# A change to a kernel

A Trainium2 kernel in raw Bass. Each change is traced through the code before it is run; then its result is given, and at the end why.

## The inputs

From the reference program:

~~~python
D_MODEL = 1024
BATCH = 1
SEQ = 1024
DEPTH = 1
CHUNK = 64
Q_BLOCK = 128
EPS = 1e-6
POOL_WIDTH = D_MODEL // 4
POOL_WINDOWS = (2, 4, 8, 16)
POOL_GROUPS = len(POOL_WINDOWS)
POOL_GROUP = POOL_WIDTH // POOL_GROUPS
GLA_WIDTH = D_MODEL // 4
GLA_HEADS = 4
GLA_HEAD_DIM = GLA_WIDTH // GLA_HEADS
GLA_GATE_RANK = 16
GLA_TAU = 16.0
FOX_WIDTH = D_MODEL - POOL_WIDTH - GLA_WIDTH
FOX_HEAD_DIM = 64
FOX_HEADS = FOX_WIDTH // FOX_HEAD_DIM
D_FF = ((-(-8 * D_MODEL // 3)) + 255) // 256 * 256
IN_SIZES = (POOL_WIDTH,
            GLA_WIDTH, GLA_WIDTH, GLA_WIDTH, GLA_WIDTH,
            GLA_GATE_RANK,
            FOX_WIDTH, FOX_WIDTH, FOX_WIDTH,
            FOX_HEADS)
IN_WIDTH = sum(IN_SIZES)
CTX_LEN = 256
GRID_W = 64
N_MIXERS = 3
N_ATTN = (DEPTH + 2) // N_MIXERS
N_FNET = (DEPTH + 1) // N_MIXERS
N_RWKV = DEPTH // N_MIXERS
NORM_EPS = 1e-6
DA_HEADS = 8
DA_HEAD_DIM = D_MODEL // DA_HEADS // 2
ROPE_BASE = 10000.0
SUBLN_EPS = 1e-5
FN_GROUPS = 8
def setup_inputs(seed=0):
    out = dict(first_inputs(seed))
    for name, value in second_inputs(seed + 1).items():
        if name != "x":
            out[name + "_2"] = value
    return out
def setup_inputs(seed=0):
    import zlib
    import numpy as np
    out = dict(_drawn_inputs(seed))
    spreads = {}
    factors = {'ln1': 3.414,
     'b_a': 3.943,
     'gla_gn': 8.0,
     'ln2': 4.226,
     'ln_f': 2.736,
     'ctx_2': 4.021,
     'c_ctx_2': 2.996,
     'norm_gain_2': 8.0,
     'ada_b_2': 3.912,
     'final_gain_2': 7.858,
     'da_lam_q_2': 8.0,
     'da_lam_k_2': 8.0,
     'da_subln_gain_2': 22.206}
    for name, (base, spread) in spreads.items():
        noise = np.random.default_rng([zlib.crc32(name.encode()), seed]).standard_normal(out[name].shape)
        drawn = base * np.exp(spread * noise) if base else spread * noise
        out[name] = jnp.asarray(drawn.astype(out[name].dtype))
    for name, factor in factors.items():
        out[name] = (out[name] * factor).astype(out[name].dtype)
    return out
~~~

## The kernel

This version passes the check below. Parts that the changes do not touch are left out, as marked.

~~~python
import math
from contextlib import ExitStack
import numpy as np
import concourse.bass as bass
from concourse import mybir
F32 = mybir.dt.float32
F32R = mybir.dt.float32r
U32 = mybir.dt.uint32
ACT = mybir.ActivationFunctionType
ALU = mybir.AluOpType
AX = mybir.AxisListType
P = 128
D = 1024
KT = D // P
SEQ = 1024
NT = SEQ // P
HALF = SEQ // 2
CTX = 256
NKEY = SEQ + CTX
NKT = NKEY // P
DH = 64
HEADS2 = 8
# ... lines 23 to 25 left out
CHUNK = 64
# ... lines 27 to 29 left out
LAMBDA_INIT = 0.8 - 0.6 * math.exp(-0.3 * 0)
# ... lines 31 to 36 stand in the diff
    def __init__(self, eng, sem, per=0, i=0):
        self.eng, self.sem, self.base, self.n, self.per = eng, sem, i * per, 0, per
    def __call__(self, ins):
        self.n += 1
        ins.then_inc(self.sem, 1)
        self.eng.wait_ge(self.sem, self.base + self.n)
    def end(self):
        assert self.n == self.per, (self.n, self.per)
class Core:
# ... lines 46 to 50 left out
        at = nc.sbuf_base
        self.wl = self.sb("w_lo", [P, 2, D], F32R)
        assert nc.sbuf_base - at == 8 * D
        self.wraw = nc.alloc_sbuf_tensor_at("w_whole", [P, 2, D], F32, offset=at)
# ... lines 55 to 61 left out
        self.ps = [self.psum[:, i * 512:(i + 1) * 512] for i in range(8)]
    def sb(self, name, shape, dt):
        return self.ctx.enter_context(self.nc.sbuf_tensor(name, shape, dt))
    def sem(self, name):
        self.sems.append(self.nc.alloc_semaphore(name))
        return self.sems[-1]
# ... lines 68 to 71 left out
class Phase:
    def __init__(self, core, name):
        self.core, self.name, self.stack = core, name, ExitStack()
# ... lines 75 to 79 left out
    def sb(self, name, shape, dt):
        return self.stack.enter_context(self.core.nc.sbuf_tensor(f"{self.name}_{name}", shape, dt))
    def sem(self, name):
# ... lines 83 to 90 stand in the diff
        self.lo = [ph.sem(f"w_lo{b}") for b in range(2)]
        self.piece_done = ph.sem("piece_done")
        self.uses = [max(bufs.count(b), 1) for b in range(2)]
    def nth(self, i, c):
        b = self.bufs[c]
# ... lines 96 to 102 stand in the diff
        else:
            final = len(self.bufs) - 1
# ... lines 105 to 119 stand in the diff
            pool.sem_inc(self.lo[b], 1)
# ... lines 121 to 130 left out
    def contract(self, pe, c, out, hi, lo, at, n, k):
        b = self.bufs[c]
        wh, wl = self.core.wh[:, b, k * P:(k + 1) * P], self.core.wl[:, b, k * P:(k + 1) * P]
        rh, rl = hi[:, k, at:at + n], lo[:, k, at:at + n]
        pe.matmul(out, wh, rh, start=(k == 0), stop=False)
        pe.matmul(out, wh, rl, start=False, stop=False)
        last = pe.matmul(out, wl, rh, start=False, stop=(k == KT - 1))
        if k == KT - 1:
            last.then_inc(self.piece_done, 1)
    def piece(self, pe, c, out, hi, lo, at, n):
        for k in range(KT):
# ... lines 142 to 174 stand in the diff
        return act.activation(self.k[r, z, :], src[r, :], ACT.Copy)
# ... lines 176 to 190 stand in the diff
        self.groups, self.width, self.gain, self.bias = groups, width, gain, bias
        self.ready = ph.sem("y_ready")
        self.turned = ph.sem("h_turned")
        self.hi = ph.sem("h_hi")
        self.lo = ph.sem("h_lo")
        self.tmp_done = ph.sem("h_tmp")
        self.tmp = ph.sb("h_tmp", [P, 2, width * P], F32) if bias else None
# ... lines 198 to 236 left out
        s_step = ph.sem("step")
# ... lines 238 to 259 left out
def norm_of_input(core):
    nc, d = core.nc, core.d
    with Phase(core, "in") as ph:
# ... lines 263 to 268 left out
        with nc.Block() as block:
# ... lines 270 to 296 left out
            @block.tensor
# ... lines 298 to 304 stand in the diff
        u = ph.sb("u", [P, 2, SEQ], F32)
# ... lines 306 to 311 left out
        fl = ph.sb("logf", [P, 2, SEQ], F32)
        one = ph.sb("one", [P, SEQ], F32)
        ws = Weights(ph, core, [0, 1, 0], [1, 3, 5], 6)
# ... lines 315 to 321 stand in the diff
                for c in range(3):
                    ws.load(sync, 0, c, d["w_in"][c, :, :])
                    if c == 1:
# ... lines 325 to 330 stand in the diff
                ws.round_hi(act, 0, 1)
                for p in range(2):
                    act.wait_ge(ws.piece_done, ws.done(0, p))
# ... lines 334 to 354 left out
                for n in range(4):
                    c, hf = n // 2, n % 2
                    act.wait_ge(s_pm, n + 1)
                    act.activation(mix[:, c, hf * HALF:(hf + 1) * HALF], ps[4 + n % 2][:, :], ACT.Copy,
                                   scale=core.cols[:, C_POOL + c:C_POOL + c + 1]).then_inc(s_pev, 1)
            @block.vector
# ... lines 361 to 381 stand in the diff
                    dve.wait_ge(s_lact, 3 * n + 3)
                    dve.tensor_scalar(dst, ps[n][:, :], core.cols[:, C_BA + pr:C_BA + pr + 1], 0.0, ALU.add, ALU.min)\
# ... lines 384 to 434 left out
def linear_attention(core, mix, la):
    nc, d, ps = core.nc, core.d, core.ps
    with Phase(core, "gla") as ph:
# ... lines 438 to 452 left out
        ws = Weights(ph, core, [0, 1] * 4, [2 * c + 1 for c in range(8)], 16)
        s_c, s_ev, s_att0 = ph.sem("consts"), ph.sem("copied"), ph.sem("att_zeroed")
# ... lines 455 to 458 left out
        chunks = lambda ap: ap.rearrange("p (n c) -> p n c", c=CHUNK)
        with nc.Block() as block:
# ... lines 461 to 569 left out
            def _(pe):
# ... lines 571 to 577 left out
                for pr in range(2):
# ... lines 579 to 621 left out
                    for n in range(2):
# ... lines 623 to 629 stand in the diff
# ... lines 630 to 633 left out
# ... lines 634 to 654 stand in the diff
        nth_pt = lambda i, h, g, kt: i * 24 + h * 12 + g * 4 + kt
        half = lambda p: slice((p % 2) * HALF, (p % 2 + 1) * HALF)
# ... lines 657 to 661 left out
# ... lines 662 to 668 stand in the diff
                        ws.load(sync, i, c, d["w_in"][11 + 3 * i + c, :, :])
            @block.gpsimd
# ... lines 671 to 676 stand in the diff
                    for slot in range(SLOTS):
                        h, qb = slot // 16, slot % 16
                        if more and slot in (0, 3, 11):
                            ws.subtract_lo(pool, i + 1, (0, 3, 11).index(slot))
                        if qb < 8:
                            n = (qb + 1) * P
                            pool.wait_ge(s["recips"], i * UNITS + h * 8 + qb + 1)
                            pool.nop(nofuse=True)
                            pool.tensor_scalar(block_of(qb)[:, 0:n], block_of(qb)[:, 0:n], rs[:, qb % 2:qb % 2 + 1], 1.0,
                                               ALU.mult, ALU.mult).then_inc(s["scaled"], 1)
                pairs(pool, body)
# ... lines 688 to 694 stand in the diff
# ... lines 695 to 702 left out
                def q_hi(n, z):
                    act.wait_ge(s["staged"], 6 * n + 2)
                    qk.round_own_q(act, st[:, 0, :], z, DH ** -0.5).then_inc(s["q_hi"], 1)
# ... lines 706 to 711 stand in the diff
                                   ACT.Copy).then_inc(s["v_hi"], 1)
                def probs(i, h, qb):
# ... lines 714 to 768 left out
# ... lines 769 to 778 stand in the diff
                    qk.rest_own_q(dve, st[:, 0, :], z, DH ** -0.5).then_inc(s["q_done"], 1)
# ... lines 780 to 800 left out
                def output(i, h, g):
                    dve.wait_ge(s["pv_done"], nth_pt(i, h, g, nkt[g] - 1) + 3)
                    r = slice(h * DH, (h + 1) * DH)
                    dve.tensor_copy(mix[r, 4 + i, g * HALF:(g + 1) * HALF], ps[O_BANK][r, :]).then_inc(s["o_read"], 1)
                def body(i, more):
                    for slot in range(SLOTS):
# ... lines 807 to 809 left out
                        if j < 8:
                            maxes(i, h, j)
                            if j:
# ... lines 813 to 822 stand in the diff
                            gate_rows(i + 1, h)
# ... lines 824 to 829 left out
# ... lines 830 to 835 stand in the diff
                    q_lo(0, z)
# ... lines 837 to 842 left out
            def _(pe):
# ... lines 844 to 869 left out
                def score(i, h, qb):
# ... lines 871 to 874 left out
                    keys = (qb + 1) * P
                    for a in range(0, keys, HALF):
# ... lines 877 to 884 stand in the diff
# ... lines 885 to 892 left out
                def times_v(i, h, g, kt):
# ... lines 894 to 901 left out
                    pe.matmul(out, v[1][:, kt, :], pt[0][:, b, c0:HALF], start=False, stop=(kt == nkt[g] - 1))\
                      .then_inc(s["pv_done"], 1)
# ... lines 904 to 909 stand in the diff
# ... lines 910 to 941 left out
    def __init__(self, ph, core, feat, w_src):
        self.core, self.feat, self.w_src = core, feat, w_src
        self.raw = ph.sb("w_raw", [P, 2, D], F32)
        self.wh = ph.sb("w_all_hi", [P, KT, D], F32R)
        self.wl = ph.sb("w_all_lo", [P, KT, D], F32R)
        self.loaded = [ph.sem(f"row_loaded{b}") for b in range(2)]
        self.fhi, self.flo, self.whi, self.wlo = (ph.sem(n) for n in ("feat_hi", "feat_lo", "row_hi", "row_lo"))
        self.mm, self.read = ph.sem("tile_mm"), ph.sem("tile_read")
# ... lines 950 to 971 left out
        ps, hh, hl = self.core.ps, self.core.hh, self.core.hl
# ... lines 973 to 1059 left out
    nc, d, ps = core.nc, core.d, core.ps
    with Phase(core, "gu") as ph:
        ws = Weights(ph, core, [0, 1], [1, 3], 4)
# ... lines 1063 to 1146 left out
        raw = ph.sb("w_raw", [P, 2, D], F32)
# ... lines 1148 to 1165 left out
        def rounds(eng, g, body, stages=()):
# ... lines 1167 to 1205 left out
                def square(t, n):
                    act.activation(sq[:, :], y[:, t, slice(0, D)], ACT.Square, accum_out=ss[:, t:t + 1]).then_inc(s_ss, 1)
                    act.wait_ge(s_ss, n)
# ... lines 1209 to 1368 left out
class FullScores:
    def __init__(self, ph, keys):
        self.q_hi = ph.sb("q_hi_twice", [P, 2, SEQ], F32R)
# ... lines 1372 to 1394 stand in the diff
class HeadWeights:
# ... lines 1396 to 1398 left out
    def __init__(self, ph, core):
        self.core = core
        self.loaded = [ph.sem(f"w_loaded{b}") for b in range(2)]
        self.hi = [ph.sem(f"w_hi{b}") for b in range(2)]
        self.lo = [ph.sem(f"w_lo{b}") for b in range(2)]
        self.piece_done = ph.sem("piece_done")
# ... lines 1405 to 1415 left out
    def round_hi(self, act, h, c):
        b = self.BUF[c]
        act.wait_ge(self.loaded[b], self.nth(h, c) * 16 + 16)
        act.activation(self.core.wh[:, b, :], self.core.wraw[:, b, :], ACT.Copy).then_inc(self.hi[b], 1)
# ... lines 1420 to 1427 left out
    def contract(self, pe, c, out, hi, lo, at, n, k):
        b = self.BUF[c]
        wh, wl = self.core.wh[:, b, k * P:(k + 1) * P], self.core.wl[:, b, k * P:(k + 1) * P]
        rh, rl = hi[:, k, at:at + n], lo[:, k, at:at + n]
        pe.matmul(out, wh, rh, start=(k == 0), stop=False)
        pe.matmul(out, wh, rl, start=False, stop=False)
        last = pe.matmul(out, wl, rh, start=False, stop=(k == KT - 1))
        if k == KT - 1:
            last.then_inc(self.piece_done, 1)
def differential_attention(core, hc):
    nc, d, ps = core.nc, core.d, core.ps
    STEPS = 2 * NKT
    TILE = "qqkkkzz"
    FROM = (0, 1, 1, 0, 2, 0, 1)
    BANK = (1, 2, 1, 2, 1, 6, 7)
    V_FROM, V_BANK = (2, 0, 1), (6, 7, 6)
    CONTEXT = 2
    TURN_BANK, O_BANK, SS_BANK, VT_BANK = (7, 6), (0, 3), (4, 7), (5, 4, 6)
    VT = ((0, 4), (4, 4), (8, 2))
    def spread(units, slots):
        share, spent, out = sum(u[2] for u in units) / slots, 0.0, [[] for _ in range(slots)]
        for p, k, c in units:
            out[min(int(spent / share), slots - 1)].append((p, k))
# ... lines 1451 to 1460 stand in the diff
        qk = FullScores(ph, NKEY)
        v = [ph.sb(n, [P, NKT, P], F32R) for n in ("v_hi", "v_lo")]
        zs = ph.sb("silu_z", [P, SEQ], F32)
        pr = ph.sb("probs", [P, 8, NKEY], F32)
# ... lines 1465 to 1467 left out
        rc = ph.sb("rope_cos", [P, HALF], F32)
# ... lines 1469 to 1477 left out
        ws = HeadWeights(ph, core)
# ... lines 1479 to 1483 left out
        def heads(eng, scores, values, next_v=lambda h: None):
# ... lines 1485 to 1492 left out
        with nc.Block() as block:
# ... lines 1494 to 1565 left out
                pool.sem_inc(s["scaled"], 2)
# ... lines 1567 to 1577 left out
            def _(act):
                act.sem_inc(s["prob0"], 1)
# ... lines 1580 to 1596 stand in the diff
                    act.wait_ge(ws.piece_done, ws.v_done(h, j))
# ... lines 1598 to 1600 left out
                def v_hi(h, j):
                    at, n = VT[j]
                    act.wait_ge(s["v_turned"], 3 * h + j + 1)
                    act.activation(v[0][:, at:at + n, :], ps[VT_BANK[j]][:, 0:n * P].rearrange("p (t m) -> p t m", t=n),
                                   ACT.Copy).then_inc(s["v_hi"], 1)
# ... lines 1606 to 1616 stand in the diff
                    act.wait_ge(s["ss_done"], 2 * h + g + 1)
# ... lines 1618 to 1621 left out
                def prob(h, qb, z):
                    u = h * 8 + qb
                    act.wait_ge(s[f"max{z}"], u + 1)
                    if z == 0:
                        act.wait_ge(s["pt_turned"], STEPS * h + NKT * (qb // 4) + NKT)
                    else:
                        act.wait_ge(s["comb"], u + 1)
                    dst = pr[:, qb, :] if z == 0 else p1[:, :]
                    act.activation(dst, core.psum[:, 1536 * z:1536 * z + NKEY], ACT.Exp, bias=nm[:, qb % 2, z:z + 1],
                                   accum_out=rs[:, qb % 2, z:z + 1]).then_inc(s[f"prob{z}"], 1)
# ... lines 1632 to 1635 left out
                def silu_z(h, j):
                    o = slice(j * HALF, (j + 1) * HALF)
                    act.wait_ge(s["z_copied"], 2 * h + j + 1)
# ... lines 1639 to 1659 stand in the diff
                    act.wait_ge(s["pt_turned"], STEPS * (h + 1) + n + 1)
                    act.wait_ge(s["pv_done"], STEPS * h + n + 1)
                    act.activation(pt[0][:, b, :], ps[TURN_BANK[b]][:, :], ACT.Copy).then_inc(s["pt_hi"], 1)
# ... lines 1663 to 1679 stand in the diff
                    hi(h, 0)
                    for n in range(STEPS):
# ... lines 1682 to 1684 left out
                            next_head(h + 1, n)
# ... lines 1686 to 1694 stand in the diff
                    ws.round_hi(act, h, "v")
# ... lines 1696 to 1699 left out
# ... lines 1700 to 1714 stand in the diff
# ... lines 1715 to 1719 left out
                def terms(h, j):
# ... lines 1721 to 1741 stand in the diff
                    dve.wait_ge(s["v_hi"], 3 * h + j + 1)
# ... lines 1743 to 1768 left out
                def gated(h, g):
# ... lines 1770 to 1775 left out
# ... lines 1776 to 1791 stand in the diff
                def scores(h, tail, more):
# ... lines 1793 to 1813 left out
# ... lines 1814 to 1823 stand in the diff
            def _(pe):
# ... lines 1825 to 1854 left out
                def turn_v(h, j):
# ... lines 1856 to 1860 left out
                    last.then_inc(s["v_turned"], 1)
# ... lines 1862 to 1868 stand in the diff
# ... lines 1869 to 1900 left out
                def scores(h, tail, more):
                    for slot in range(16):
# ... lines 1903 to 1905 left out
                        for p, k in (z_and_v if more else z_alone)[slot]:
                            if p < 7:
                                contract(h, p, k)
# ... lines 1909 to 1917 stand in the diff
                            turn(h, n + 1, more)
                        if n:
                            times_v(h, n)
                        if more:
                            for p, k in chunks[n]:
                                contract(h + 1, p, k)
                            if n in (16, 17):
                                if n == 17:
                                    pe.wait_ge(s["ln"], 2 * h + 2)
# ... lines 1927 to 1933 stand in the diff
# ... lines 1934 to 1945 left out
    nc, d, ps = core.nc, core.d, core.ps
# ... lines 1947 to 1953 left out
        s_f = [ph.sem(f"feat{k}") for k in range(KT)]
# ... lines 1955 to 2010 left out
def program(nc, d):
    with ExitStack() as ctx:
        core = Core(nc, ctx, d)
        modulation(core)
        norm_of_input(core)
# ... lines 2016 to 2028 stand in the diff
            hid = mlp.enter_context(nc.sbuf_tensor("hid", [P, FT, SEQ], F32))
            gate_and_up(core, hid)
            down(core, hid)
        with ExitStack() as second:
            hc = [second.enter_context(nc.sbuf_tensor(n, [P, KT, CTX], F32R)) for n in ("hc_hi", "hc_lo")]
            context_norm(core, hc)
            differential_attention(core, hc)
        with ExitStack() as last:
            feat = last.enter_context(nc.sbuf_tensor("feat", [P, KT, SEQ], F32))
# ... lines 2038 to 2054 left out
    same = (p[:, None] // CHUNK == p[None, :] // CHUNK) & (p[:, None] <= p[None, :])
# ... lines 2056 to 2118 left out
~~~

## The check

Each version is built for the chip and then run in the instruction-level simulator with its race detector on. The run must end, and the outputs must be finite and agree with the reference within bounds. A version can fail by a data race, a semaphore race, a deadlock, NaN or inf, wrong values, a read of memory that it has not written, or a refusal by the build. The simulator fills memory that was never written with NaN and refuses most reads of bytes that still belong to an earlier tile. The race detector takes semaphore waits and drains, with what follows from them, as order. Queue order serves between TensorE's matmuls and transposes, except in the row-tile case below; on another engine it does not order a compute instruction's write after an earlier compute instruction's read, whatever the distance. It also counts as data races, when nothing orders them, two engines on one PSUM bank and 32-partition quadrant, reads included; two matmuls from different row tiles of one tiling mode into one bank and quadrant; and two Pool instructions in which different Q7 cores both read or both write the same 16 partitions, the cores being counted from each operand's start partition. A wait on an engine's compute instruction covers its earlier compute instructions. Most reads of SBUF or PSUM bytes last written under another tensor's name are refused, padding included.

## Change 1, to the kernel above

~~~diff
--- before.py
+++ after.py
@@ -31,6 +31,7 @@
 NEG = -2.0 ** 120
 C_LN1, C_LN2, C_NG, C_POOL, C_BA, C_GN, C_ADA, C_SUB, C_BF = 0, 8, 16, 24, 26, 28, 30, 54, 55
 NCOLS = 56
+GATE_ROWS = (0, 8, 32, 40, 64, 72, 96, 104)
 K_ID, K_BLK, K_NEG, K_INVC, K_INVW, K_SEL = 0, 128, 256, 384, 416, 418
 NK = 426
 class Steps:
@@ -83,8 +84,9 @@
         return self.core.sem(f"{self.name}_{name}")
 class Weights:
     def __init__(self, ph, core, bufs, last, pieces, raws=2):
-        self.raw = ph.sb("w_raw", [P, raws, D], F32)
-        self.raw_of = [b % raws for b in range(2)]
+        self.in_place = raws == 0
+        self.raw = core.wraw if self.in_place else ph.sb("w_raw", [P, raws, D], F32)
+        self.raw_of = [b % max(raws, 1) if raws else b for b in range(2)]
         self.core, self.bufs, self.last, self.pieces = core, bufs, last, pieces
         self.loaded = [ph.sem(f"w_loaded{b}") for b in range(2)]
         self.hi = [ph.sem(f"w_hi{b}") for b in range(2)]
@@ -96,7 +98,9 @@
         return i * self.uses[b] + self.bufs[:c].count(b)
     def load(self, sync, i, c, src):
         b = self.bufs[c]
-        if self.raw.shape[1] == 2:
+        if self.in_place:
+            self.wait_free(sync, i, c)
+        elif self.raw.shape[1] == 2:
             sync.wait_ge(self.lo[b], self.nth(i, c) + 1)
         elif c:
             sync.wait_ge(self.lo[self.bufs[c - 1]], self.nth(i, c - 1) + 2)
@@ -105,15 +109,19 @@
             before = self.bufs[final]
             sync.wait_ge(self.lo[before], self.nth(i, final) + 2 - self.uses[before])
         sync.dma_start(self.raw[:, self.raw_of[b], :], src).then_inc(self.loaded[b], 16)
+    def wait_free(self, eng, i, c):
+        b = self.bufs[c]
+        before = [x for x in range(c) if self.bufs[x] == b]
+        if before:
+            eng.wait_ge(self.piece_done, (i + 1) * self.pieces + self.last[before[-1]] + 1)
+        else:
+            final = [x for x in range(len(self.bufs)) if self.bufs[x] == b][-1]
+            eng.wait_ge(self.piece_done, i * self.pieces + self.last[final] + 1)
     def round_hi(self, act, i, c):
         b = self.bufs[c]
         act.wait_ge(self.loaded[b], self.nth(i, c) * 16 + 16)
-        before = [x for x in range(c) if self.bufs[x] == b]
-        if before:
-            act.wait_ge(self.piece_done, (i + 1) * self.pieces + self.last[before[-1]] + 1)
-        else:
-            final = [x for x in range(len(self.bufs)) if self.bufs[x] == b][-1]
-            act.wait_ge(self.piece_done, i * self.pieces + self.last[final] + 1)
+        if not self.in_place:
+            self.wait_free(act, i, c)
         act.activation(self.core.wh[:, b, :], self.raw[:, self.raw_of[b], :], ACT.Copy).then_inc(self.hi[b], 1)
     def start_lo(self, pool):
         for b in range(2):
@@ -142,33 +150,20 @@
             self.contract(pe, c, out, hi, lo, at, n, k)
     def done(self, i, p):
         return (i + 1) * self.pieces + p + 1
-class Scores:
-    def __init__(self, ph, keys):
+class GatedScores:
+    def __init__(self, ph):
         self.q_hi = ph.sb("q_hi_twice", [P, 2, SEQ], F32R)
-        self.q_lo = ph.sb("q_lo", [P, SEQ], F32R)
-        self.k = ph.sb("k_hi_lo", [P, 2, keys], F32R)
+        self.q_lo = ph.sb("q_lo_and_gates", [P, 2, SEQ], F32R)
+        self.k = ph.sb("k_hi_lo", [P, 2, SEQ], F32R)
+        self.k_hi = ph.sb("k_hi_and_gates", [P, 2, SEQ], F32R)
         self.rows = [slice(z * DH, (z + 1) * DH) for z in range(2)]
-    def round_q(self, act, src, at, n, scale):
-        for z in range(2):
-            for r in self.rows:
-                last = act.activation(self.q_hi[r, z, at:at + n], src[self.rows[z], 0:n], ACT.Copy, scale=scale)
-        return last
     def round_own_q(self, act, src, z, scale):
         return act.activation(self.q_hi[self.rows[z], z, :], src[self.rows[z], :], ACT.Copy, scale=scale)
     def copy_q(self, dve, z):
         return dve.tensor_copy(self.q_hi[self.rows[1 - z], z, :], self.q_hi[self.rows[z], z, :])
-    def round_k(self, act, src, at, n):
-        for z, r in enumerate(self.rows):
-            last = act.activation(self.k[r, z, at:at + n], src[r, 0:n], ACT.Copy)
-        return last
-    def rest_q(self, dve, src, at, n, scale):
-        for z, r in enumerate(self.rows):
-            last = dve.scalar_tensor_tensor(self.q_lo[r, at:at + n], src[r, 0:n], scale,
-                                            self.q_hi[r, z, at:at + n].bitcast(F32), ALU.mult, ALU.subtract)
-        return last
     def rest_own_q(self, dve, src, z, scale):
         r = self.rows[z]
-        return dve.scalar_tensor_tensor(self.q_lo[r, :], src[r, :], scale, self.q_hi[r, z, :].bitcast(F32),
+        return dve.scalar_tensor_tensor(self.q_lo[r, z, :], src[r, :], scale, self.q_hi[r, z, :].bitcast(F32),
                                         ALU.mult, ALU.subtract)
     def round_own_k(self, act, src, z):
         r = self.rows[z]
@@ -176,15 +171,18 @@
     def rest_own_k(self, dve, src, z):
         r = self.rows[z]
         return dve.tensor_tensor(self.k[self.rows[1 - z], z, :], src[r, :], self.k[r, z, :].bitcast(F32), ALU.subtract)
-    def rest_k(self, dve, src, at, n):
-        for z, r in enumerate(self.rows):
-            last = dve.tensor_tensor(self.k[self.rows[1 - z], z, at:at + n], src[r, 0:n],
-                                     self.k[r, z, at:at + n].bitcast(F32), ALU.subtract)
-        return last
+    def round_second_k(self, act, src, z):
+        r = self.rows[z]
+        return act.activation(self.k_hi[r, z, :], src[r, :], ACT.Copy)
+    def gates_of_queries(self, dve, z, rows_of_gates, chosen):
+        r = self.rows[1 - z]
+        return dve.tensor_scalar(self.q_lo[r, z, :], rows_of_gates[r, :], chosen[r, :], None, ALU.mult)
+    def gates_of_keys(self, dve, z, hi, factor, rest):
+        r = self.rows[1 - z]
+        return dve.scalar_tensor_tensor(self.k_hi[r, z, :], hi[r, :], factor[r, :], rest[r, :], ALU.mult, ALU.add)
     def multiply(self, pe, out, z, queries, keys, stop):
         pe.matmul(out, self.q_hi[:, z, queries], self.k[:, z, keys], start=True, stop=False)
-        r = self.rows[z]
-        return pe.matmul(out, self.q_lo[r, queries], self.k[r, z, keys], start=False, stop=stop)
+        return pe.matmul(out, self.q_lo[:, z, queries], self.k_hi[:, z, keys], start=False, stop=stop)
 class Transposes:
     def __init__(self, ph, core, y, hi, lo, groups, width, gain, bias=None):
         self.core, self.y, self.hi_t, self.lo_t = core, y, hi, lo
@@ -298,7 +296,7 @@
             def _(pe):
                 for g in range(2):
                     tr.pe(pe, g)
-def gates_and_pool(core, mix, la, tbase, rf):
+def gates_and_pool(core, mix, la, gates):
     nc, d, ps = core.nc, core.d, core.ps
     with Phase(core, "gate") as ph:
         gaf = ph.sb("gaf", [P, SEQ], F32)
@@ -315,7 +313,7 @@
         s_c, s_gaf, s_u, s_pool = ph.sem("consts"), ph.sem("gaf_copied"), ph.sem("u_copied"), ph.sem("pool_step")
         s_pooled, s_pm, s_pev = ph.sem("pooled"), ph.sem("pool_mm"), ph.sem("pool_out")
         s_lm, s_lact, s_ldve = ph.sem("la_mm"), ph.sem("la_act"), ph.sem("la_dve")
-        s_f, s_fact = ph.sem("f_step"), ph.sem("f_act")
+        s_f, s_fact, s_spread = ph.sem("f_step"), ph.sem("f_act"), ph.sem("f_spread")
         with nc.Block() as block:
             @block.sync
             def _(sync):
@@ -325,6 +323,10 @@
                         sync.dma_start(wp[:, :, :], d["w_pool"]).then_inc(s_c, 16)
                         sync.dma_start(wa[:, :], d["w_a_up"]).then_inc(s_c, 16)
                         sync.dma_start(kc[:, :], d["shape_consts"][:, K_INVC:K_INVC + 34]).then_inc(s_c, 16)
+                sync.wait_ge(s_f, 4)
+                for r in GATE_ROWS:
+                    sync.dma_start(gates[r:r + 8, :], fl[32:40, 0, :]).then_inc(s_spread, 16)
+                sync.wait_ge(s_spread, 16 * len(GATE_ROWS))
             @block.scalar
             def _(act):
                 ws.round_hi(act, 0, 0)
@@ -361,21 +363,12 @@
             def _(dve):
                 f = Steps(dve, s_f)
                 dve.memset(one[:, :], 1.0)
-                dve.memset(tbase[:, :], 0.0)
-                f(dve.memset(rf[:, :].bitcast(F32), 0.0))
-                for q in (0, 64):
-                    dve.memset(tbase[q:q + 8, :], 1.0)
-                    last = dve.memset(rf[q + 32:q + 40, :].bitcast(F32), 1.0)
-                f(last)
+                f(dve.memset(gates[:, :], 0.0))
                 dve.wait_ge(s_gaf, 2)
                 f(dve.tensor_scalar(fl[32:40, 1, :], gaf[32:40, :], core.cols[32:40, C_BF:C_BF + 1], 0.0, ALU.add, ALU.min))
                 dve.wait_ge(s_fact, 3)
                 f(dve.tensor_tensor(fl[32:40, 1, :], fl[32:40, 1, :], fl[32:40, 0, :], ALU.subtract))
                 f(dve.tensor_tensor_scan(fl[32:40, 0, :], one[32:40, :], fl[32:40, 1, :], 0.0, ALU.mult, ALU.add))
-                f(dve.tensor_scalar(rf[0:8, :], fl[32:40, 0, :], -1.0, None, ALU.mult))
-                f(dve.tensor_scalar(tbase[32:40, :], rf[0:8, :].bitcast(F32), -1.0, None, ALU.mult))
-                f(dve.tensor_tensor(tbase[96:104, :], fl[32:40, 0, :], tbase[32:40, :], ALU.subtract))
-                f(dve.tensor_scalar(rf[64:72, :], tbase[96:104, :], -1.0, None, ALU.mult))
                 for n in range(4):
                     pr, hf = n // 2, n % 2
                     dst = la[:, pr, hf * HALF:(hf + 1) * HALF]
@@ -623,7 +616,7 @@
                         pe.wait_ge(s_oev, 4 * pr + 2 * n + 2)
                         pe.matmul(ps[4 + n][:, :], blk[:, :], sq[:, n * HALF:(n + 1) * HALF], start=True, stop=True)\
                           .then_inc(s_sm, 1)
-def forgetting_attention(core, mix, tbase, rf):
+def forgetting_attention(core, mix, gates):
     nc, d, ps = core.nc, core.d, core.ps
     PAIRS, UNITS = 4, 16
     SLOTS, PIECE_BANK, O_BANK, FIRST_BANKS = 32, 7, 6, (6, 7)
@@ -634,21 +627,23 @@
     ends = {t: p for t in range(SLOTS) for p, k in units[t] if k == KT - 1}
     assert len(ends) == 6
     with Phase(core, "fox") as ph:
-        qk = Scores(ph, SEQ)
+        qk = GatedScores(ph)
         v = [ph.sb(n, [P, NT, P], F32R) for n in ("v_hi", "v_lo")]
         st = ph.sb("next_qkv", [P, 3, SEQ], F32)
-        th = ph.sb("f_rows", [P, 2, SEQ], F32R)
         pe_s = ph.sb("p_small", [P, 4, HALF], F32)
         pe_l = ph.sb("p_large", [P, 4, SEQ], F32)
         pt = [ph.sb(n, [P, 2, HALF], F32R) for n in ("pt_hi", "pt_lo")]
         sel = ph.sb("sel", [P, 8, 1], F32)
+        parts = ph.sb("gate_parts", [P, 6, 1], F32)
         idr = ph.sb("ident_r", [P, P], F32R)
         ngr = ph.sb("causal_r", [P, P], F32R)
         nm = ph.sb("neg_max", [P, 2], F32)
         rs = ph.sb("row_sum", [P, 2], F32)
         cst = st[:, 0, 0:P]
-        ws = Weights(ph, core, [0, 1, 0], [1, 3, 5], 6, raws=1)
-        names = ("consts consts_r staged q_hi k_hi q_done k_done v_turned v_hi v_done f_rows scored maxed probs recips scaled "
+        gates_hi = v[1][:, :, :].rearrange("p t m -> p (t m)")
+        key_rest, query_rest = pe_l[:, 0, :], pe_l[:, 1, :]
+        ws = Weights(ph, core, [0, 1, 0], [1, 3, 5], 6, raws=0)
+        names = ("consts sel_rows parts gates_hi gate_rests gate_rows k_gates k_copied consts_r staged q_hi k_hi q_done k_done v_turned v_hi v_done f_rows scored maxed probs recips scaled "
                  "pt_turned pt_hi pt_lo pv_done o_read")
         s = {n: ph.sem(n) for n in names.split()}
         nkt = (4, 8)
@@ -662,7 +657,9 @@
         with nc.Block() as block:
             @block.sync
             def _(sync):
-                sync.dma_start(sel[:, :, 0], d["shape_consts"][:, K_SEL:K_SEL + 8]).then_inc(s["consts"], 16)
+                sync.wait_ge(s["parts"], 1)
+                for r in GATE_ROWS:
+                    sync.dma_start(sel[r:r + 8, :, 0], d["shape_consts"][0:8, K_SEL:K_SEL + 8]).then_inc(s["sel_rows"], 16)
                 sync.dma_start(cst, d["shape_consts"][:, K_NEG:K_NEG + P]).then_inc(s["consts"], 16)
                 with sync.Fori(0, PAIRS) as i:
                     for c in range(3):
@@ -671,6 +668,7 @@
             def _(pool):
                 ws.start_lo(pool)
                 pool.sem_inc(s["scaled"], 2)
+                pool.memset(sel[:, :, :], 0.0).then_inc(s["parts"], 1)
                 for c in range(3):
                     ws.subtract_lo(pool, 0, c)
                 def body(i, more):
@@ -688,7 +686,8 @@
             @block.scalar
             def _(act):
                 act.sem_inc(s["probs"], 2)
-                act.wait_ge(s["consts"], 32)
+                act.activation(gates_hi, gates[:, :], ACT.Copy).then_inc(s["gates_hi"], 1)
+                act.wait_ge(s["consts"], 16)
                 act.activation(idr[:, :], core.ident[:, :], ACT.Copy)
                 act.activation(ngr[:, :], cst, ACT.Copy).then_inc(s["consts_r"], 1)
                 act.wait_ge(s["consts_r"], 1)
@@ -706,6 +705,7 @@
                 def k_hi(n, z):
                     act.wait_ge(s["staged"], 6 * n + 4)
                     qk.round_own_k(act, st[:, 1, :], z).then_inc(s["k_hi"], 1)
+                    qk.round_second_k(act, st[:, 1, :], z).then_inc(s["k_copied"], 1)
                 def v_hi(n, j):
                     act.wait_ge(s["v_turned"], 2 * n + j + 1)
                     act.activation(v[0][:, 4 * j:4 * j + 4, :], ps[PIECE_BANK][:, :].rearrange("p (t m) -> p t m", t=4),
@@ -769,10 +769,31 @@
             def _(dve):
                 dve.sem_inc(s["pt_lo"], 2)
                 dve.sem_inc(s["o_read"], 1)
-                dve.wait_ge(s["consts"], 32)
+                step = Steps(dve, s["gate_rows"])
+                def gate_terms():
+                    step(dve.memset(parts[:, :, :], 0.0))
+                    for half in (0, DH):
+                        k_rows, k_first = slice(half, half + 16), slice(half, half + 8)
+                        q_rows, q_first = slice(half + 32, half + 48), slice(half + 32, half + 40)
+                        dve.memset(parts[q_rows, 0, :], -1.0)
+                        dve.memset(parts[q_rows, 1, :], 1.0)
+                        dve.memset(parts[k_rows, 2, :], 1.0)
+                        dve.memset(parts[k_rows, 3, :], 1.0)
+                        dve.memset(parts[k_rows, 4, :], -1.0)
+                        step(dve.memset(parts[q_rows, 5, :], 1.0))
+                        dve.memset(parts[q_first, 0, :], 1.0)
+                        dve.memset(parts[q_first, 1, :], 0.0)
+                        dve.memset(parts[k_first, 3, :], -1.0)
+                        step(dve.memset(parts[k_first, 4, :], 0.0))
+                    dve.tensor_scalar(key_rest, gates[:, :], parts[:, 4, :], parts[:, 5, :], ALU.mult, ALU.add)
+                    step(dve.tensor_scalar(query_rest, gates[:, :], parts[:, 1, :], parts[:, 2, :], ALU.mult, ALU.add))
+                    dve.wait_ge(s["gates_hi"], 1)
+                    hi = gates_hi.bitcast(F32)
+                    for z in range(2):
+                        qk.gates_of_keys(dve, z, hi, parts[:, 3, :], key_rest)
+                    step(dve.scalar_tensor_tensor(gates[:, :], hi, parts[:, 0, :], query_rest, ALU.mult, ALU.add))
                 def gate_rows(i, h):
-                    dve.tensor_scalar(th[:, h, :], tbase[:, :], sel[:, 2 * i + h, :], None, ALU.mult)\
-                       .then_inc(s["f_rows"], 1)
+                    qk.gates_of_queries(dve, h, gates[:, :], sel[:, 2 * i + h, :]).then_inc(s["f_rows"], 1)
                 def q_lo(n, z):
                     dve.wait_ge(s["q_hi"], 2 * n + z + 1)
                     qk.copy_q(dve, z)
@@ -813,10 +834,9 @@
                                 recip(i, h, j - 1)
                         if j == 8:
                             recip(i, h, 7)
+                            output(i, h, 0)
                         if j >= 4:
                             turned(i, h, j // 8, j - 4 if j < 8 else j - 8)
-                        if j == 8:
-                            output(i, h, 0)
                         if not more:
                             continue
                         if j == 13:
@@ -830,6 +850,8 @@
                     output(i, 1, 1)
                     if more:
                         v_lo(i + 1, 1)
+                gate_terms()
+                dve.wait_ge(s["sel_rows"], 16 * len(GATE_ROWS))
                 gate_rows(0, 0)
                 gate_rows(0, 1)
                 for z in range(2):
@@ -877,8 +899,7 @@
                         n = min(HALF, keys - a)
                         at = 1024 * (qb % 2) + a
                         out = core.psum[:, at:at + n]
-                        qk.multiply(pe, out, h, c0, slice(a, a + n), stop=False)
-                        pe.matmul(out, th[:, h, c0], rf[:, a:a + n], start=False, stop=(a + n < keys))
+                        qk.multiply(pe, out, h, c0, slice(a, a + n), stop=(a + n < keys))
                     pe.matmul(core.psum[:, at + n - P:at + n], idr[:, :], ngr[:, :], start=False, stop=True)\
                       .then_inc(s["scored"], 1)
                 def turn(i, h, g, kt):
@@ -904,6 +925,7 @@
                 def body(i, more):
                     pe.wait_ge(s["q_done"], 2 * i + 2)
                     pe.wait_ge(s["k_done"], 2 * i + 2)
+                    pe.wait_ge(s["k_copied"], 2 * i + 2)
                     for slot in range(SLOTS):
                         h, j = slot // 16, slot % 16
                         if slot == 16:
@@ -1372,23 +1394,26 @@
         self.q_lo = ph.sb("q_lo_twice", [P, 2, SEQ], F32R)
         self.k = ph.sb("k_hi_lo", [P, 2, keys], F32R)
         self.rows = [slice(z * DH, (z + 1) * DH) for z in range(2)]
-    def round_q(self, act, src, z, at, n, scale):
-        for r in self.rows:
-            last = act.activation(self.q_hi[r, z, at:at + n], src[self.rows[z], 0:n], ACT.Copy, scale=scale)
+    def round_q(self, act, src, at, n, scale):
+        for z in range(2):
+            for r in self.rows:
+                last = act.activation(self.q_hi[r, z, at:at + n], src[self.rows[z], 0:n], ACT.Copy, scale=scale)
         return last
-    def rest_q(self, dve, src, z, at, n, scale):
-        r = self.rows[z]
-        for out in self.rows:
-            last = dve.scalar_tensor_tensor(self.q_lo[out, z, at:at + n], src[r, 0:n], scale,
-                                            self.q_hi[r, z, at:at + n].bitcast(F32), ALU.mult, ALU.subtract)
+    def rest_q(self, dve, src, at, n, scale):
+        for z, r in enumerate(self.rows):
+            for out in self.rows:
+                last = dve.scalar_tensor_tensor(self.q_lo[out, z, at:at + n], src[r, 0:n], scale,
+                                                self.q_hi[r, z, at:at + n].bitcast(F32), ALU.mult, ALU.subtract)
         return last
-    def round_k(self, act, src, z, at, n):
-        r = self.rows[z]
-        return act.activation(self.k[r, z, at:at + n], src[r, 0:n], ACT.Copy)
-    def rest_k(self, dve, src, z, at, n):
-        r = self.rows[z]
-        return dve.tensor_tensor(self.k[self.rows[1 - z], z, at:at + n], src[r, 0:n],
-                                 self.k[r, z, at:at + n].bitcast(F32), ALU.subtract)
+    def round_k(self, act, src, at, n):
+        for z, r in enumerate(self.rows):
+            last = act.activation(self.k[r, z, at:at + n], src[r, 0:n], ACT.Copy)
+        return last
+    def rest_k(self, dve, src, at, n):
+        for z, r in enumerate(self.rows):
+            last = dve.tensor_tensor(self.k[self.rows[1 - z], z, at:at + n], src[r, 0:n],
+                                     self.k[r, z, at:at + n].bitcast(F32), ALU.subtract)
+        return last
     def multiply(self, pe, out, z, queries, keys):
         pe.matmul(out, self.q_hi[:, z, queries], self.k[:, z, keys], start=True, stop=False)
         return pe.matmul(out, self.q_lo[:, z, queries], self.k[:, z, keys], start=False, stop=True)
@@ -1451,10 +1476,10 @@
             spent += c
         return out
     SHARING = 16
-    before, *chunks = spread([(p, k, 0.5 if FROM[p] == CONTEXT else 1.0) for p in range(5) for k in range(KT)], SHARING + 1)
+    chunks = spread([(p, k, 0.5 if FROM[p] == CONTEXT else 1.0) for p in range(5) for k in range(KT)], SHARING)
     chunks += [[] for _ in range(STEPS - SHARING)]
     end = [max(n for n in range(STEPS) if (p, KT - 1) in chunks[n]) for p in range(5)]
-    z_and_v = spread([(p, k, 0.5 if p == 7 else 0.75 if p == 5 else 1.0) for p in range(5, 10) for k in range(KT)], 16)
+    z_and_v = spread([(p, k, 0.5 if p == 7 else 1.0) for p in range(5, 10) for k in range(KT)], 16)
     z_alone = spread([(p, k, 1.0) for p in range(5, 7) for k in range(KT)], 14) + [[], []]
     ended = lambda slots: {n: p for n in range(16) for p, k in slots[n] if k == KT - 1}
     with Phase(core, "diff") as ph:
@@ -1580,17 +1605,17 @@
                 act.sem_inc(s["prob1"], 1)
                 act.sem_inc(s["ln"], 1)
                 act.sem_inc(s["o_copied"], 1)
-                def qk_hi(h, j, z):
+                def qk_hi(h, j):
                     if j < 4:
                         act.wait_ge(s["rotated"], 4 * h + j + 1)
                     else:
                         act.wait_ge(ws.piece_done, ws.done(h, 4))
                     if j < 2:
-                        last = qk.round_q(act, rc, z, FROM[j] * HALF, HALF, DH ** -0.5)
+                        last = qk.round_q(act, rc, FROM[j] * HALF, HALF, DH ** -0.5)
                     elif j < 4:
-                        last = qk.round_k(act, rc, z, FROM[j] * HALF, HALF)
+                        last = qk.round_k(act, rc, FROM[j] * HALF, HALF)
                     else:
-                        last = qk.round_k(act, ps[BANK[4]], z, SEQ, CTX)
+                        last = qk.round_k(act, ps[BANK[4]], SEQ, CTX)
                     last.then_inc(s["qk_hi"], 1)
                 def v_copy(h, j, again=True):
                     n, at = CTX if V_FROM[j] == CONTEXT else HALF, V_FROM[j] * HALF
@@ -1606,11 +1631,10 @@
                 def next_v_hi(h, j):
                     act.wait_ge(s["pv_done"], STEPS * (h - 1) + NKT + VT[j][0] + VT[j][1] + 2)
                     v_hi(h, j)
-                def output(h, g):
+                def outputs(h, g):
                     act.wait_ge(s["pv_done"], STEPS * h + NKT * (g + 1) + 2)
                     act.wait_ge(s["o_step"], 2 * h + g + 1)
                     act.activation(ob[:, :], ps[O_BANK[g]][:, :], ACT.Copy).then_inc(s["o_copied"], 1)
-                def square(h, g):
                     act.wait_ge(s["o_stored"], 16 * (2 * h + g) + 16)
                     act.activation(rt[:, :], ps[O_BANK[g]][:, :], ACT.Square).then_inc(s["o_copied"], 1)
                 def rstd(h, g):
@@ -1639,21 +1663,18 @@
                     act.activation(zs[:, o], zs[:, o], ACT.Silu).then_inc(s["z_done"], 1)
                 def next_head(h, n):
                     for p in range(4):
-                        for z in range(2):
-                            if n == end[p] + 2 + z:
-                                qk_hi(h, p, z)
-                    if n == end[3] + 3:
-                        for z in range(2):
-                            qk_hi(h, 4, z)
+                        if n == end[p] + 2:
+                            qk_hi(h, p)
+                    if n == end[3] + 2:
+                        qk_hi(h, 4)
                     if n == 2:
                         ws.round_hi(act, h, "k")
-                    if n == 8:
+                    if n == 10:
                         ws.round_hi(act, h, "z")
                     for j, at in enumerate((16, 18, 19)):
                         if n == at:
                             if j == 2:
-                                output(h - 1, 1)
-                                square(h - 1, 1)
+                                outputs(h - 1, 1)
                             next_v_hi(h, j)
                 def hi(h, n):
                     b = n % 2
@@ -1663,17 +1684,14 @@
                 def scores(h, tail, more):
                     pieces = ended(z_and_v if more else z_alone)
                     for slot in range(16):
-                        p = pieces.get(slot)
-                        if slot < 15:
-                            prob(h, slot // 2, slot % 2)
+                        prob(h, slot // 2, slot % 2)
                         if slot == 1 and tail:
                             rstd(h - 1, 1)
+                        p = pieces.get(slot)
                         if p in (5, 6):
                             z_copy(h, p - 5)
                         elif p is not None:
                             v_copy(h + 1, p - 7)
-                        if slot == 15:
-                            prob(h, slot // 2, slot % 2)
                         if slot == 9 and more:
                             ws.round_hi(act, h + 1, "q")
                 def values(h, more):
@@ -1686,9 +1704,7 @@
                         if n in (3, 5):
                             silu_z(h, (n - 3) // 2)
                         if n == 10:
-                            output(h, 0)
-                        if n == 11:
-                            square(h, 0)
+                            outputs(h, 0)
                         if n == 13:
                             rstd(h, 0)
                 def next_v(h):
@@ -1700,15 +1716,14 @@
                 ws.round_hi(act, 0, "k")
                 for j in range(3):
                     v_hi(0, j)
-                for j in range(5):
-                    if j == 2:
-                        ws.round_hi(act, 0, "z")
-                    for z in range(2):
-                        qk_hi(0, j, z)
+                for j in range(2):
+                    qk_hi(0, j)
+                ws.round_hi(act, 0, "z")
+                for j in range(2, 5):
+                    qk_hi(0, j)
                 next_v(1)
                 heads(act, scores, values, next_v)
-                output(HEADS2 - 1, 1)
-                square(HEADS2 - 1, 1)
+                outputs(HEADS2 - 1, 1)
                 rstd(HEADS2 - 1, 1)
             @block.vector
             def _(dve):
@@ -1721,21 +1736,21 @@
                     dve.wait_ge(s["rope"], 32 * h + (16, 32, 32, 48)[j])
                     dve.wait_ge(ws.piece_done, ws.done(h, j))
                     if j:
-                        dve.wait_ge(s["qk_done"], 10 * h + 2 * j)
+                        dve.wait_ge(s["qk_done"], 5 * h + j)
                     dve.tensor_tensor(rc[:, :], ps[BANK[j]][:, :], rope[:, 0, :], ALU.mult).then_inc(s["cos_term"], 1)
                     dve.stream_shuffle(rsn[:, :], ps[BANK[j]][:, :], swap).then_inc(s["shuffled"], 1)
                 def rotated(h, j):
                     dve.wait_ge(s["cos_term"], 4 * h + j + 1)
                     dve.wait_ge(s["sin_term"], 4 * h + j + 1)
                     dve.tensor_tensor(rc[:, :], rc[:, :], rsn[:, :], ALU.add).then_inc(s["rotated"], 1)
-                def qk_lo(h, j, z):
-                    dve.wait_ge(s["qk_hi"], 10 * h + 2 * j + z + 1)
+                def qk_lo(h, j):
+                    dve.wait_ge(s["qk_hi"], 5 * h + j + 1)
                     if j < 2:
-                        last = qk.rest_q(dve, rc, z, FROM[j] * HALF, HALF, DH ** -0.5)
+                        last = qk.rest_q(dve, rc, FROM[j] * HALF, HALF, DH ** -0.5)
                     elif j < 4:
-                        last = qk.rest_k(dve, rc, z, FROM[j] * HALF, HALF)
+                        last = qk.rest_k(dve, rc, FROM[j] * HALF, HALF)
                     else:
-                        last = qk.rest_k(dve, ps[BANK[4]], z, SEQ, CTX)
+                        last = qk.rest_k(dve, ps[BANK[4]], SEQ, CTX)
                     last.then_inc(s["qk_done"], 1)
                 def v_lo(h, j):
                     at, n = VT[j]
@@ -1776,16 +1791,14 @@
                     dve.tensor_tensor(rt[:, :], rt[:, :], zs[:, g * HALF:(g + 1) * HALF], ALU.mult).then_inc(s["o_ready"], 1)
                 def next_head(h, n):
                     for p in range(4):
-                        for z in range(2):
-                            if n == end[p] + 2 + z:
-                                qk_lo(h, p, z)
+                        if n == end[p] + 2:
+                            qk_lo(h, p)
                         if n == end[p] + 1:
                             rotated(h, p)
                         if n == end[p]:
                             terms(h, p)
-                    if n == end[3] + 3:
-                        for z in range(2):
-                            qk_lo(h, 4, z)
+                    if n == end[3] + 2:
+                        qk_lo(h, 4)
                     for j, at in enumerate((16, 18, 19)):
                         if n == at:
                             v_lo(h, j)
@@ -1814,10 +1827,8 @@
                 for j in range(4):
                     terms(0, j)
                     rotated(0, j)
-                    for z in range(2):
-                        qk_lo(0, j, z)
-                for z in range(2):
-                    qk_lo(0, 4, z)
+                    qk_lo(0, j)
+                qk_lo(0, 4)
                 heads(dve, scores, values)
                 gated(HEADS2 - 1, 1)
             @block.tensor
@@ -1862,7 +1873,7 @@
                 def score(h, qb, z):
                     pe.wait_ge(s[f"prob{z}"], h * 8 + qb + 1)
                     if qb == 0 and z == 0:
-                        pe.wait_ge(s["qk_done"], 10 * h + 10)
+                        pe.wait_ge(s["qk_done"], 5 * h + 5)
                     if qb == 0 and z == 1:
                         pe.wait_ge(s["v_done"], 3 * h + 2)
                         pe.wait_ge(s["o_copied"], 4 * h + 1)
@@ -1909,9 +1920,6 @@
                             else:
                                 contract_v(h + 1, p - 7, k)
                 def values(h, more):
-                    if more:
-                        for p, k in before:
-                            contract(h + 1, p, k)
                     turn(h, 0, more)
                     for n in range(STEPS):
                         if n + 1 < STEPS:
@@ -1927,7 +1935,7 @@
                                 turn_v(h + 1, n - 16)
                         if n == 0:
                             times_v(h, 0)
-                        if n == 12:
+                        if n == 11:
                             squares(h, 0)
                     if more:
                         turn_v(h + 1, 2)
@@ -2016,13 +2024,12 @@
         with ExitStack() as first:
             mix = first.enter_context(nc.sbuf_tensor("mix", [P, KT, SEQ], F32))
             with ExitStack() as gates:
-                tbase = gates.enter_context(nc.sbuf_tensor("gate_rows", [P, SEQ], F32))
-                rf = gates.enter_context(nc.sbuf_tensor("gate_rows_key", [P, SEQ], F32R))
+                gate_rows = gates.enter_context(nc.sbuf_tensor("gate_rows", [P, SEQ], F32))
                 with ExitStack() as decays:
                     la = decays.enter_context(nc.sbuf_tensor("log_decay", [P, 2, SEQ], F32))
-                    gates_and_pool(core, mix, la, tbase, rf)
+                    gates_and_pool(core, mix, la, gate_rows)
                     linear_attention(core, mix, la)
-                forgetting_attention(core, mix, tbase, rf)
+                forgetting_attention(core, mix, gate_rows)
             mixer_output(core, mix)
         core.clear_semaphores()
         with ExitStack() as mlp:
~~~

### Trace

1. Inventory, in diff order.
- `GATE_ROWS`: eight row groups of 8.
- `Weights`: `raws=0` loads into `core.wraw` (the bytes of `w_lo`). The `piece_done` wait moves from `round_hi` to `load`.
- `GatedScores`: `q_lo` gets a z axis, `k_hi` is new, and one 128-row matmul replaces two.
- `gates_and_pool`: `tbase` and `rf` become one `gates`, filled by 8 DMAs on `s_spread`.
- Fox: `th` goes; `parts`, `gates_hi` (in `v_lo`), rests in `pe_l`, seven semaphore names, `sel` by memset plus 8 DMAs, `gate_terms`, `k_copied`; `output(i, h, 0)` moves before `turned`.
- Differential attention: per-z steps merge (10 per head becomes 5), `before` chunk removed, `output`/`square` merged, slots shifted.
- `program`: one gate tensor.

2. Space in fox. `q_lo` +4 KiB and `k_hi` +8 KiB; `th` −8, `w_raw` −4, `rf` −4, plus 24 bytes of `parts`. The total falls by about 4 KiB, so space closes.

3. In-place weights: can a load overwrite live `w_lo`? bufs [0,1,0], last [1,3,5], pieces 6. i=0: c=0 waits `piece_done` ≥ 6, c=1 ≥ 4, c=2 ≥ 6+1+1 = 8. `done(0,p)` = 7+p, so counting starts at 6 and 8 means piece 1 is finished, the last user of c=0. i=1: 12, 10, 14; i=3: 24, 22, 26. Each is the completion of the last matmul reading that half, hence of `wh` too. `round_hi` waits `loaded`, which follows that wait, so dropping its own wait loses nothing. `raw_of` = [0,1]. The body of `subtract_lo` is left out; it must read `wh`, which `hi` announces, so Pool writes after ScalarE's read. `HeadWeights.round_hi` already reads `core.wraw` the same way.

4. Could the later load deadlock? Load c=2 of i+1 needs piece 1 of i+1. Previously ScalarE's `round_hi` waited for that same count, so the cycle of PE, sync, ScalarE and Pool gains only a DMA. Pool blocks at slot 11 in `subtract_lo(pool, i + 1, 2)`, after it has scaled blocks 0 to 7 of the first head; piece 1 needs nothing from Pool beyond slots 0 to 5. Load (i+1, 0) needs `piece_done` ≥ 6(i+1)+6, met in iteration i−1. It closes.

5. Gates. `f` counts: memset 1, min 2, subtract 3, scan 4. `sync.wait_ge(s_f, 4)` therefore follows both the memset of `gates` and the scan that wrote `fl[32:40, 0, :]`. Eight DMAs give 128, and sync waits for 128 before the block ends, so `fl` outlives the reads. ScalarE's part that raises `s_fact` is left out; a wait there on old counts of `s_f` cannot be seen. The DVE step it serves is `dve.wait_ge(s_fact, 3)`, and the log-sigmoid can be formed from `gaf` without `fl[.., 1, :]`.

6. `sel`. Pool memsets all of it, then increments `parts`; sync waits 1, then writes rows r to r+7; DVE waits 128. `consts` now has one DMA and ScalarE waits 16. The counts agree.

7. `parts` by rows. Key rows 0:16 and 64:80, query rows 32:48 and 96:112. Starts 0, 32, 64, 96 are aligned with quadrants. The zeroing, the wide memsets and the narrow overwrites are separated by `step`, which waits each time and covers earlier DVE work. Values: key first rows: factor −1, rest 0, giving −hi; key second rows: hi − F; query rows on the key side: 1. Query side: first hi, second F − hi, key rows 1. The dot product is F_q − F_k, with `sel` choosing one head by zeroing the others. Rows outside have zero gates, zero factors and zero `sel`, so they are finite.

8. Is every byte of the second matmul written? `q_lo[rows[z], z]` by `rest_own_q`, `q_lo[rows[1-z], z]` by `gates_of_queries`; `k_hi[rows[z], z]` by `round_second_k`, the other half by `gates_of_keys`. All outputs are F32R. Products: q_hi·k_hi, q_hi·k_lo, q_lo·k_hi, gates: the old terms exactly. `stop` keeps its old role, with the mask matmul last.

9. Ordering of those writes. `gates_of_keys` has no increment, but the next `step` waits, and `f_rows` comes later. PE waits `k_copied` ≥ 2i+2; two increments per iteration. PE's wait on `f_rows` falls in left-out lines, but the names and counts are unchanged. Overwrites at i+1: `round_second_k` stands beside `round_own_k`, which already had to follow PE's first matmul of that head; `scored` rides a still later matmul, so it covers both reads. `gate_rows(i+1, h)` at j=13 comes after `maxes` for all eight blocks, as `th` did.

10. `st[:, 1, :]` has a second ScalarE reader. Could staging of the next pair overwrite it unordered? PE waits `k_copied` before the first score; later staging on ScalarE follows, through `maxed`, waits on `scored`. That chain covers the read.

11. Borrowed buffers. `gates_hi` lies in `v_lo`, written by ScalarE and read by DVE under the same tensor. DVE's later `v_lo` write is a write after read on one engine, where queue order is not enough; the final `step` wait of `gate_terms` closes it. `pe_l` rests are read before that wait; ScalarE writes probabilities only after `scored`, which follows. `gates` is rewritten after `gates_hi` and after the step that covers the two `tensor_scalar` reads.

12. Operands: both pointer scalars are F32 `[P, 1]`, and SBUF inputs share the start rows `r`, so the Trainium skill's warning on two SBUF inputs in different quadrants does not bite.

13. DVE now does `output(i,h,0)` before `turned(i,h,1,0)`. Can it lock? `pv_done` ≥ nth+3 with nth at kt=3 needs `pt_hi`/`pt_lo` of kt 3, made at j=7. A turn of g=1, kt=0 on PE needs block 7 scaled (`recip(i,h,7)` precedes `output`) and a bank freed two turns earlier: `pt_lo` starts at 2. Nothing that `output` waits for needs the delayed `turned`. PE's slot body is partly left out.

14. Differential counts: `qk_hi` 5h+j+1, `terms` 5h+j, PE 5h+5; all agree. Chunks: total 36, share 2.25, ends [3,6,10,13,15]. p=0 runs terms 3, rotated 4, hi/lo 5; p=1 6–8; p=2 10–12; p=3 13–15, then piece 4 at 15. No overlap on `rc`. PE finishes piece 4 in its n=15, needing `pt_lo` of 15 (made one step earlier), so the ScalarE wait there resolves.

15. Weights there: q's last piece ends at n=6, `z` rounded at 10; `k` rounded at 2, first used at n=7 (16/2.25). z pieces end at slots 3 and 6, `q` rounded at slot 9. All are in order.

16. `outputs(h,0)` at n=10 waits 20h+12, then `o_stored`. Squares on PE at n=11 follow. Sync's order is left out; rope's reload would need DVE's terms at n=10, which do not depend on ScalarE's later work. The slot-15 `prob` does not need `v_copy`, so swapping them is harmless.

17. Weighing: no fault found. The riskiest new access is the DMA into `core.wraw` over `w_lo` still being multiplied, closed by `eng.wait_ge(self.piece_done, ...)` in `wait_free`. Remaining risk is a deadlock from unseen waits on `s_f` or sync order. The forecast is a pass.

Verdict before the run: it passes the check (chance of passing: 77 in 100).

### Result

The version passed the check. It also gave the right result on a Trainium2 chip.

## Why change 1 passed

A near version failed with a data race:

~~~text
RaceCondition: Serialization hazard (Pool instruction with Q7 core 0 reading SBUF partitions 64-79 then Pool instruction with Q7 core 4 reading SBUF partitions 64-79): the earlier instruction is Pool instruction #42 and engine Pool is only synchronized with Pool instructions through #40 when the current instruction issues; two Q7 cores both reading, or both writing, the same 16 SBUF partitions at the same time can corrupt data and hang the Pool engine (seen on trn2 hardware). Make the Pool engine wait for the earlier instruction's completion before it issues the current one.
Earlier instruction:
[cut]
~~~

From that version to this one:

~~~diff
--- before.py
+++ after.py
@@ -172,7 +172,7 @@
         r = self.rows[z]
         return dve.tensor_tensor(self.k[self.rows[1 - z], z, :], src[r, :], self.k[r, z, :].bitcast(F32), ALU.subtract)
-    def copy_own_k(self, pool, z):
+    def round_second_k(self, act, src, z):
         r = self.rows[z]
-        return pool.tensor_copy(self.k_hi[r, z, :], self.k[r, z, :])
+        return act.activation(self.k_hi[r, z, :], src[r, :], ACT.Copy)
     def gates_of_queries(self, dve, z, rows_of_gates, chosen):
         r = self.rows[1 - z]
@@ -667,8 +667,4 @@
             @block.gpsimd
             def _(pool):
-                def k_copy(n, z):
-                    pool.wait_ge(s["k_hi"], 2 * n + z + 1)
-                    pool.nop(nofuse=True)
-                    qk.copy_own_k(pool, z).then_inc(s["k_copied"], 1)
                 ws.start_lo(pool)
                 pool.sem_inc(s["scaled"], 2)
@@ -676,12 +672,7 @@
                 for c in range(3):
                     ws.subtract_lo(pool, 0, c)
-                    if c == 1:
-                        for z in range(2):
-                            k_copy(0, z)
                 def body(i, more):
                     for slot in range(SLOTS):
                         h, qb = slot // 16, slot % 16
-                        if more and slot in (27, 28):
-                            k_copy(i + 1, slot - 27)
                         if more and slot in (0, 3, 11):
                             ws.subtract_lo(pool, i + 1, (0, 3, 11).index(slot))
@@ -715,4 +706,5 @@
                     act.wait_ge(s["staged"], 6 * n + 4)
                     qk.round_own_k(act, st[:, 1, :], z).then_inc(s["k_hi"], 1)
+                    qk.round_second_k(act, st[:, 1, :], z).then_inc(s["k_copied"], 1)
                 def v_hi(n, j):
                     act.wait_ge(s["v_turned"], 2 * n + j + 1)
~~~

The riskiest new access is the second copy of the keys' high part, `k_hi[r, z, :]`, since `rows[1]` is a half tile starting at partition 64. Here ScalarE fills it: `return act.activation(self.k_hi[r, z, :], src[r, :], ACT.Copy)`, and PE waits `s["k_copied"], 2 * i + 2` before scoring.

The near version used `pool.tensor_copy(self.k_hi[r, z, :], self.k[r, z, :])`. For z=1 the operand starts at partition 64, so Q7 core 0 reads 64-79. A Pool instruction starting at 0 gives those partitions to core 4. The message's core 0 therefore points to the z=1 copy as #42; the later instruction is likely `subtract_lo` for c=2, which follows `k_copy(0, z)` when `c == 1`. Pool was synchronized only through #40. `k_copied` was waited on by PE; no printed Pool line waits for it.

The deciding rule comes from the message: two Pool instructions in which different cores read the same 16 partitions need a completion wait between them. The Trainium skill's GPSIMD page agrees that consecutive Pool instructions are no barrier between cores. In the passing version the printed Pool operands, `sel[:, :, :]` and `block_of(qb)[:, 0:n]`, take all partitions, and the half-tile Pool copy is gone. The copies at slots 27 and 28 of the near version raise the same question; not run to that point.

The trace in hindsight. The forecast was right. Steps 8 and 9 carried most: every half of `k_hi` has a writer, and PE waits for `k_copied`. Step 3's counts recompute: 6, 4, 8 for i=0 and 24, 22, 26 for i=3.

The trace never compared the start partitions of Pool operands, the point on which the near version failed; it ranked the DMA into `core.wraw` as riskiest.

Steps 3, 5, 9, 10, 13, 15 and 16 rested partly on left-out lines: `subtract_lo`, ScalarE's `s_fact` part, the staging, PE's slots, `BUF`, sync's order. The pass settles in the simulator step 17's doubt about deadlock from unseen waits on `s_f` or sync order.

To carry over. When a copy of half the partitions is given to Pool, compare its start partition with the neighbouring Pool instructions and look for a Pool wait on its completion. If there is none, check whether another engine does the copy, as ScalarE does here.
